# Transformer block with mLSTM, state-space and differential attention branches and gated FFN

A Trainium2 kernel in Tile, and a series of changes to it. Each change is traced through the code, then its result is given.

The kernel normalises and modulates its input into `hlat` and `hctx`, then runs three branches (mLSTM, state-space and differential attention), merges them through tanh gates into `zacc`, and finishes with an output projection and a gated FFN. Projections use high and low float32r halves, which `split` makes for the weights, and accumulate in PSUM tiles from `psl` and `pss`. `run` interleaves a main generator with a fill generator, so projections and merges of one branch are written between the steps of another. SBUF tiles come from tagged rings such as `t2` (13 slots), `t3` (9) and `y` (4). Tile derives all semaphores from the reads and writes, and the written order of a tag's tiles fixes the order in which they take slots.

## The inputs

The reference program's inputs, by name, type and shape:

~~~text
x: float32 [1, 512, 1024]
c: float32 [1, 1024]
ctx: float32 [1, 256, 1024]
c_ctx: float32 [1024]
w_mod: float32 [1, 1024, 6144]
b_mod: float32 [1, 6144]
norm1_g: float32 [1, 1024]
norm2_g: float32 [1, 1024]
w_in: float32 [1, 1024, 8224]
m_conv_w: float32 [1, 3, 1024]
m_conv_b: float32 [1, 1024]
m_igate_b: float32 [1, 2, 4]
m_fgate_b: float32 [1, 2, 4]
m_norm_g: float32 [1, 512]
a_qnorm_g: float32 [1, 64]
a_knorm_g: float32 [1, 64]
a_lambda: float32 [1, 4, 64]
a_subln_g: float32 [1, 128]
s_conv_w: float32 [1, 3, 1024]
s_conv_b: float32 [1, 1024]
s_dt_bias: float32 [1, 2, 8]
s_a_log: float32 [1, 2, 8]
s_d: float32 [1, 8]
s_norm_g: float32 [1, 512]
w_branch_m: float32 [1, 512, 1024]
w_branch_a: float32 [1, 512, 1024]
w_branch_s: float32 [1, 512, 1024]
w_out: float32 [1, 1024, 1024]
w_up: float32 [1, 1024, 5632]
ffn_conv_w: float32 [1, 3, 5632]
w_down: float32 [1, 2816, 1024]
~~~

## The kernel

This version passes the check below. Parts that the changes do not touch are left out, as marked.

~~~python
import math
from contextlib import ExitStack
import numpy as np
import concourse.bass as bass
import concourse.tile as tile
from concourse import mybir
from concourse.masks import make_identity
F32 = mybir.dt.float32
F32R = mybir.dt.float32r
I32 = mybir.dt.int32
AF = mybir.ActivationFunctionType
ALU = mybir.AluOpType
AX = mybir.AxisListType
PSUM = bass.MemoryType.PSUM
P = 128
D = 1024
NK = D // P
T = 512
TC = 256
NT = T + TC
FF = 2816
NF = FF // P
EPS = 1e-6
NEG = -1.0e30
LAM_INIT = 0.8 - 0.6 * math.exp(0.0)
C_QM, C_KM, C_VM, C_OM, C_GM = 0, 512, 1024, 1536, 2048
C_AQ, C_AK, C_AV, C_Z, C_X = 2064, 2576, 3088, 3600, 4112
C_B, C_C, C_DT, C_G = 4624, 4880, 5136, 5152
R_BM, R_MCW, R_MCB, R_SCW, R_SCB = 0, 48, 72, 80, 104
R3_MN, R3_SN, R3_SUB, R3_G = 4, 8, 12, 16
def build(tc, a, out):
    nc = tc.nc
    V, S, G, PE = nc.vector, nc.scalar, nc.gpsimd, nc.tensor
    es = ExitStack()
    def pool(name, bufs, space=None):
        kw = {"space": space} if space is not None else {}
        return tc.tile_pool(name=name, bufs=bufs, **kw)
    cst = es.enter_context(pool("cst", 1))
    wp = es.enter_context(pool("wp", 2))
    pl_pool = es.enter_context(pool("pl", 1, PSUM))
    ps_pool = []
    def open_ps(nps, nsc):
        if ps_pool:
            ps_pool.pop().close()
        st = ExitStack()
        ps_pool.append(st)
        st.tl = st.enter_context(pool("ps", nps, PSUM)) if nps else None
        st.sc = st.enter_context(pool("sc", nsc, PSUM)) if nsc else None
    open_ps(4, 0)
    lane = [None]
    turn = [0]
    NBK = (2, 2)
    def psl():
        w = lane[0]
        if w is None:
            turn[0] = (turn[0] + 1) % 4
            w = (0, 1, 0, 1)[turn[0]]
        return pl_pool.tile([P, 512], F32, tag="pl%d" % w, name="pl%d" % w, bufs=NBK[w])
    def pss():
        if ps_pool[0].tl is None:
            return psl()
        return ps_pool[0].tl.tile([P, 512], F32, tag="ps", name="psx")
    def mm(o, l, r, start=True, stop=True):
        return PE.matmul(o, l, r, start=start, stop=stop)
    def tt(eng, o, x, y, op):
        eng.tensor_tensor(out=o, in0=x, in1=y, op=op)
    def stt(o, x, sc, y, op0, op1):
        V.scalar_tensor_tensor(out=o, in0=x, scalar=sc, in1=y, op0=op0, op1=op1)
    def ts(eng, o, x, s1, s2=None, op0=ALU.mult, op1=ALU.add):
        if s2 is None:
            eng.tensor_scalar(out=o, in0=x, scalar1=s1, scalar2=None, op0=op0)
        else:
            eng.tensor_scalar(out=o, in0=x, scalar1=s1, scalar2=s2, op0=op0, op1=op1)
    def act(o, x, f, bias=None, scale=None, accum=None):
        kw = {}
        if bias is not None:
            kw["bias"] = bias
        if scale is not None:
            kw["scale"] = scale
        if accum is not None:
            kw["accum_out"] = accum
        return S.activation(o, x, f, **kw)
    mrow = cst.tile([P, 256], F32, name="mrow")
    ident = cst.tile([P, P], F32, name="ident")
    make_identity(nc, ident)
    identr = cst.tile([P, P], F32R, name="identr")
    V.tensor_copy(identr, ident)
    I2 = cst.tile([P, 64], F32R, name="I2")
    tt(V, I2, ident[:, 0:64], ident[:, 64:128], ALU.add)
    masks = cst.tile([P, 2, P], F32, name="masks")
    G.memset(masks, 0.0)
    G.affine_select(out=masks[:, 0, :], in_=masks[:, 0, :], compare_op=ALU.is_ge, fill=NEG, base=0,
                    pattern=[[1, P]], channel_multiplier=-1)
    G.affine_select(out=masks[:, 1, :], in_=masks[:, 1, :], compare_op=ALU.is_ge, fill=NEG, base=0,
                    pattern=[[-1, P]], channel_multiplier=1)
    rsn = [0]
    def rstd(o, ssq, n, inv):
        rsn[0] += 1
        tg = "rs%d" % (rsn[0] % 3)
        x = cst.tile([P, 80], F32, tag=tg, name=tg, bufs=1)
        x, t = x[:, 0:n], x[:, 40:40 + n]
        ts(V, x, ssq, inv, EPS, ALU.mult, ALU.add)
        ts(V, o.bitcast(I32), x.bitcast(I32), -0.5, 1597463007.0, ALU.mult, ALU.add)
        ts(V, x, x, -0.5)
        for _ in range(3):
            tt(V, t, x, o, ALU.mult)
            tt(V, t, t, o, ALU.mult)
            stt(o, t, 1.5, o, ALU.add, ALU.mult)
    MT = cst.tile([P, 4, NK, 2], F32, name="MT")
    A1 = cst.tile([P, NK, 2], F32, name="A1")
    A2 = cst.tile([P, NK], F32, name="A2")
    scl = cst.tile([P, NK, 32], F32, name="scl")
    PT = cst.tile([P, 3, P], F32, name="PT")
    ssq2 = cst.tile([P, 4, 4], F32, name="ssq2")
    rsq2 = cst.tile([P, 4], F32, name="rsq2")
    lamcol = cst.tile([P, 4], F32, name="lamcol")
    subcol = cst.tile([P, 1], F32, name="subcol")
    gcol = cst.tile([P, 8], F32, name="gcol")
    NG = cst.tile([P, 16], F32, name="NG")
    def run(main, n_main=1, fill=(), n_fill=0, hp=0, lanes=False):
        main, fill = iter(main), iter(fill)
        done = i = 0
        while True:
            lane[0] = 1 if lanes else None
            with tc.high_priority(hp) if hp else ExitStack():
                end = next(main, "end") == "end"
            if end:
                break
            lane[0] = 0 if lanes else None
            i += 1
            while done < n_fill * i / n_main:
                if next(fill, "end") == "end":
                    done = n_fill
                    break
                done += 1
        for _ in fill:
            pass
        lane[0] = None
    sp = [0]
    def split(hi, lo, src):
        S.copy(hi, src)
        sp[0] += 1
        tt(G if sp[0] % 3 == 0 else V, lo, src, hi.bitcast(F32), ALU.subtract)
    def wpiece(w, k0, nk, c0, nc_):
        r = wp.tile([P, 1024], F32, tag="wr", name="wr", bufs=2).rearrange("p (k c) -> p k c", c=nc_)
        lo = wp.tile([P, 1024], F32R, tag="wl", name="wl", bufs=4).rearrange("p (k c) -> p k c", c=nc_)
        nc.sync.dma_start(r, w.rearrange("(k p) c -> p k c", p=P)[:, k0:k0 + nk, c0:c0 + nc_])
        hi = wp.tile([P, 1024], F32R, tag="wh", name="wh", bufs=4).rearrange("p (k c) -> p k c", c=nc_)
        split(hi, lo, r)
        return hi, lo
    w_in = a["w_in"][0]
    def wcol(c0):
        return wpiece(w_in, 0, NK, c0, P)
    def wblk(w, c0):
        return [wpiece(w, 0, 4, c0, 256), wpiece(w, 4, 4, c0, 256)]
    def proj_part(w, pl, pc, ks):
        hi, lo = w
        for k in ks:
            for n, (wt, v) in enumerate(((hi, 0), (hi, 1), (lo, 0))):
                st, sp_ = k == 0 and n == 0, k == NK - 1 and n == 2
                if pl is not None:
                    mm(pl, wt[:, k, :], hlat[v][:, k, :], st, sp_)
                if pc is not None:
                    mm(pc[:, 0:TC], wt[:, k, :], hctx[v][:, k, :], st, sp_)
    def proj_cm(w, lat=True, ctxt=False):
        pl = psl() if lat else None
        pc = psl() if ctxt else None
        proj_part(w, pl, pc, range(NK))
        return pl, pc
    pre = {}
    def proj_w(c0, lat=True, ctxt=False):
        return pre.pop(c0) if c0 in pre else proj_cm(wcol(c0), lat, ctxt)
    NS, NE, HP1, EX = 2, 3, 0, 3
    W = D // NS
    KW, QW = W // P, W // 256
    xp = es.enter_context(pool("xp", 1))
    hp = es.enter_context(pool("hp", 1))
    hlat = [hp.tile([P, NK, T], F32R, tag="hl%d" % v, name="hl%d" % v) for v in range(2)]
    hct = hp.tile([P, 2, NK, TC], F32R, tag="hc", name="hct")
    hctx = [hct[:, v] for v in range(2)]
    last = [None, None]
    def mod_cols(s, slot, m):
        tp = pss()
        for c in range(2):
            PE.transpose(out=tp[:, c * P:(c + 1) * P], in_=m[:, c * P:(c + 1) * P], identity=ident)
        for c in range(2):
            tt(V, MT[:, slot].rearrange("p (q c) r -> p q c r", c=2)[:, :, c, :],
               tp[:, c * P:(c + 1) * P].rearrange("p (q r) -> p q r", r=32)[:, :, 0:2],
               PT[:, 0, s * 8:s * 8 + 8].rearrange("p (q c) -> p q c", c=2)[:, :, c:c + 1].broadcast_to([P, 4, 2]), ALU.add)
    def mod_bc(s, bm, m, dst, mul=1.0):
        G.memset(bm, 0.0)
        for q in range(4):
            nc.sync.dma_start(bm[32 * q:32 * q + 1, :], a["b_mod"][0:1, s * D + q * 256:s * D + (q + 1) * 256])
        tt(V, m, m, bm, ALU.add)
        for q in range(4):
            ps = pss()
            mm(ps[:, 0:256], ident[:, 32 * q:32 * q + 1].broadcast_to([P, P]), m)
            act(dst[:, q * 256:(q + 1) * 256], ps[:, 0:256], AF.Copy, scale=mul)
    wgs = ExitStack()
    wgp = wgs.enter_context(pool("wgp", 1))
    with pool("ph0", 1) as p0:
        crow = p0.tile([32, P], F32, name="crow")
        nc.sync.dma_start(crow[0:8, :], a["c"][0].rearrange("(r c) -> r c", c=P))
        nc.sync.dma_start(crow[8:16, :], a["c_ctx"].rearrange("(r c) -> r c", c=P))
        wv = w_in.rearrange("(k p) c -> p k c", p=P)
        wgr = wgp.tile([P, NK, 32], F32, name="wgr")
        nc.sync.dma_start(wgr[:, :, 0:16], wv[:, :, C_GM:C_GM + 16])
        nc.sync.dma_start(wgr[:, :, 16:32], wv[:, :, C_DT:C_DT + 16])
        xs = p0.tile([P, 6, D], F32, name="xs")
        for i in range(3):
            src = a["ctx"][0] if i == 0 else a["x"][0, (i - 1) * 256:i * 256]
            nc.sync.dma_start(xs[:, 2 * i:2 * i + 2, :], src.rearrange("(j p) c -> p j c", p=P))
            if i == 0:
                nc.sync.dma_start(crow[16:24, :], a["norm1_g"][0].rearrange("(r c) -> r c", c=P))
                nc.sync.dma_start(crow[24:32, :], a["norm2_g"][0].rearrange("(r c) -> r c", c=P))
        V.memset(scl, 0.0)
        tp = pss()
        PE.transpose(out=tp[:, 0:32], in_=crow, identity=ident[0:32, 0:32])
        act(scl[:, :, 0:2], tp[:, 0:16].rearrange("p (r k) -> p k r", r=2), AF.Silu)
        V.tensor_copy(NG, tp[:, 16:32])
        ssq = p0.tile([P, 6], F32, name="ssq")
        rs = p0.tile([P, 6], F32, name="rs")
        xT = p0.tile([P, NK, NT], F32, name="xT")
        for i in range(3):
            for t in (2 * i, 2 * i + 1):
                junk = p0.tile([P, D], mybir.dt.bfloat16, tag="junk", name="junk", bufs=1)
# ... lines 227 to 230 left out
            for k in range(0, NK, 2):
                tp = pss()
                for n in range(4):
                    PE.transpose(out=tp[:, n * P:(n + 1) * P], in_=xs[:, 2 * i + n % 2, (k + n // 2) * P:(k + n // 2 + 1) * P],
                                 identity=ident)
                o = xT[:, k:k + 2, i * 256:(i + 1) * 256]
                if k % 4:
                    V.tensor_copy(o, tp.rearrange("p (k c) -> p k c", k=2))
                else:
                    S.copy(o, tp.rearrange("p (k c) -> p k c", k=2))
        wg = wgp.tile([P, NK, P], F32, name="wg")
        wgh = wgp.tile([P, NK, P], F32R, name="wgh")
        wgl = wgp.tile([P, NK, P], F32R, name="wgl")
        V.memset(wg, 0.0)
        prm = p0.tile([P, 3, P], F32, name="prm")
        V.memset(prm[:, 2, :], 0.0)
        V.memset(prm[96:128, 0, :], 0.0)
        def prow(which, r0, src):
            G.dma_start(prm[r0:r0 + src.shape[0], which, :], src)
        def rows(name):
            x = a[name][0]
            if len(x.shape) == 1:
                return x.rearrange("(r c) -> r c", c=P)
            return x.rearrange("k (r c) -> (k r) c", c=P)
        def grow(r, off, src):
            G.dma_start(prm[r:r + 1, 2, :].rearrange("o (d x) -> o d x", x=32)[:, off // 32:off // 32 + 2,
                                                                               off % 32:off % 32 + src.shape[2]], src)
        prow(0, R_BM, rows("b_mod"))
        prow(0, R_MCW, rows("m_conv_w"))
        prow(0, R_MCB, rows("m_conv_b"))
# ... lines 261 to 273 left out
        def pt(w):
            tp = pss()
            PE.transpose(out=tp[:, 0:P], in_=prm[:, w, :], identity=ident)
            V.tensor_copy(PT[:, w, :], tp[:, 0:P])
        for d in range(2):
            V.tensor_copy(wg[:, :, 32 * d:32 * d + 4], wgr[:, :, d * 8:d * 8 + 4])
# ... lines 280 to 282 left out
        def h_part(n):
            ps = pss() if n else psl()
            for k in range(NK):
                r = p0.tile([P, 2, W], F32, tag="wm", name="wm", bufs=20 // QW // 2)
# ... lines 287 to 294 left out
            R = 64 * QW
            m = p0.tile([P, 256], F32, tag="xw", name="msb", bufs=3)
# ... lines 297 to 346 left out
    def proj_tm(w, t):
        pl = psl()
        h_, t0 = (hctx, t) if t < 2 else (hlat, t - 2)
        tsl = slice(t0 * P, (t0 + 1) * P)
        for k in range(NK):
            hi, lo = w[k // 4]
            for n, (wt, v) in enumerate(((hi, 0), (lo, 0), (hi, 1))):
                mm(pl[:, 0:256], h_[v][:, k, tsl], wt[:, k % 4, :], k == 0 and n == 0, k == NK - 1 and n == 2)
        return pl[:, 0:256]
    def conv3(o, u, n, w0, w1, w2, b=None):
        if b is None:
            act(o, u, AF.Copy, scale=w1) if not hasattr(w1, "shape") else act(o, u, AF.Identity, scale=w1)
        else:
            act(o, u, AF.Identity, scale=w1, bias=b)
        stt(o[:, 1:n], u[:, 0:n - 1], w0, o[:, 1:n], ALU.mult, ALU.add)
        stt(o[:, 0:n - 1], u[:, 1:n], w2, o[:, 0:n - 1], ALU.mult, ALU.add)
    def pcol(which, r):
        return PT[:, which, r:r + 1]
# ... lines 365 to 372 left out
    def zx(name):
        return xp.tile([P, T], F32, tag="zx", name=name, bufs=8)
    zacc = [zx("zacc") for _ in range(NK)]
    def t2(dt=F32):
        return up.tile([P, 512], dt, tag="t2", name="t2", bufs=13)
    def t3(dt=F32):
        return up.tile([P, 780], dt, tag="t3", name="t3", bufs=9)
    def c4(dt=F32):
        return up.tile([P, 1040], dt, tag="c4", name="c4", bufs=2)
    def xw():
        return up.tile([P, 256], F32, tag="xw", name="xw", bufs=3)
    def ybuf():
        return yp.tile([P, 1024], F32R, tag="y", name="y", bufs=4)
    def ytile():
        y_ = ybuf()
        return y_[:, 0:T], y_[:, T:2 * T]
    def junk(n):
        return up.tile([P, 256], mybir.dt.bfloat16, tag="jk", name="jk", bufs=2)[:, 0:n]
    def sm(n):
        return up.tile([P, 40], F32, tag="sm", name="sm", bufs=9)[:, 0:n]
    def v3(x, c, n=None):
        return (x if n is None else x[:, 0:n]).rearrange("p (j c) -> p j c", c=c)
    def to_cm(y, col):
        tp = pss()
        for j in range(4):
            PE.transpose(out=tp[:, j * P:(j + 1) * P], in_=y[:, j, :], identity=ident)
        hi, lo = ytile()
        act(hi, tp, AF.Identity, scale=col)
        stt(lo, tp, col, hi.bitcast(F32), ALU.mult, ALU.subtract)
        return hi, lo
    def conv_b(o, u, n, wrow, brow, ci):
        conv3(o, u, n, pcol(0, wrow + ci), pcol(0, wrow + 8 + ci), pcol(0, wrow + 16 + ci), pcol(0, brow + ci))
    TA = t3()[:, 0:NT].rearrange("p (t c) -> p t c", c=P)
    TB = v3(t2(), P)
    DEC = t2()[:, 0:384].rearrange("p (a b) -> p a b", b=6)
    NM2 = t2(F32R)
    dbc = up.tile([P, 8], F32, name="dbc")
    G.dma_start(dbc, a["s_d"].broadcast_to([P, 8]))
    def lam_prep():
        lp = xw().rearrange("p (j f) -> p j f", f=64)
        G.dma_start(lp, a["a_lambda"].rearrange("o j f -> o (j f)").broadcast_to([P, 256]).rearrange("p (j f) -> p j f", f=64))
        lv = lp.rearrange("p (i j) f -> p i j f", j=2)
        lq = up.tile([P, P], F32, tag="kw", name="lq", bufs=4).rearrange("p (i f) -> p i f", f=64)
        tt(V, lq, lv[:, :, 0, :], lv[:, :, 1, :], ALU.mult)
        V.tensor_reduce(out=lamcol[:, 0:2], in_=lq, op=ALU.add, axis=AX.X)
        act(lamcol[:, 0:2], lamcol[:, 0:2], AF.Exp)
        tt(V, lamcol[:, 2:3], lamcol[:, 1:2], lamcol[:, 0:1], ALU.subtract)
        ts(V, lamcol[:, 2:3], lamcol[:, 2:3], -LAM_INIT, None, ALU.add)
    def gate_rows():
        H = slice(64, 128)
        L_ = slice(0, 64)
        I_ = t3()[0:64, 0:NT]
        X = t3()[:, 0:NT]
# ... lines 426 to 429 left out
        E = t3()[:, 0:NT]
# ... lines 431 to 433 left out
        U = t3()[:, 0:NT]
        ts(V, U[H], E[H], 1.0, None, ALU.add)
        LN = t3()[:, 0:NT]
# ... lines 437 to 443 left out
        L = t3()[0:64, 0:NT]
# ... lines 445 to 447 left out
        LD = t3()[0:64, 0:NT]
# ... lines 449 to 456 left out
        F = t3()[0:64, 0:NT]
        M = t3()[0:64, 0:NT]
        def scan(o, d0, d1, init, op0, op1):
            V.tensor_tensor_scan(out=o, data0=d0, data1=d1, initial=init, op0=op0, op1=op1)
# ... lines 461 to 467 left out
        def t6(x):
            return x.rearrange("p (t c) -> p t c", c=P)
# ... lines 470 to 476 left out
        NM = t3()[0:64, 0:NT]
# ... lines 478 to 503 left out
        on = up.tile([P, P], F32, tag="kw", name="on", bufs=4)[0:64]
# ... lines 505 to 519 left out
    KSC = 128.0 ** -0.5
    SEQ_T = ((0, 1, 2, 3, 4), (1, 0, 5, 4, 3))
    SEG = ((0, TC), (TC, NT))
    def conv_all(o, pl, pc, wrow, brow, ci):
        conv_b(o[:, 0:TC], pc[:, 0:TC], TC, wrow, brow, ci)
        conv_b(o[:, TC:NT], pl, T, wrow, brow, ci)
    def m_proj(hq, st):
        st["q"], st["k"], st["v"] = [], [], []
        def vals():
            for _ in range(2 - len(st["v"])):
                v = v3(t3(), 130)
                G.memset(v[:, :, 128:130], 1.0)
                st["v"].append(v)
        if hq == 0:
            vals()
        for hh in range(2):
            h = 2 * hq + hh
            pl, _ = proj_w(C_QM + h * P)
            q = t2()
            conv_b(q, pl, T, R_MCW, R_MCB, h)
            st["q"].append(q)
            yield
            pl, pc = proj_w(C_KM + h * P, True, True)
            k = t3()[:, 0:NT]
            conv_all(k, pl, pc, R_MCW, R_MCB, 4 + h)
            st["k"].append(k)
            yield
        if hq:
            for x in st["q"] + st["k"]:
                act(x, x, AF.Silu)
        w = wblk(w_in, C_VM + hq * 256)
        vals()
        for t in range(6):
            pt = proj_tm(w, t)
            for hh in range(2):
                S.copy(st["v"][hh][:, t, 0:P], pt[:, hh * P:(hh + 1) * P])
            if t % 2:
                yield
    def m_core(hq, st, ys):
        hb = [v3(t2(), P) for _ in range(2)]
        sq = sm(8)
        for hh in range(2):
# ... lines 562 to 571 left out
            for i in range(5):
                for d in range(2):
                    t = SEQ_T[d][i]
                    kw = up.tile([P, P], F32, tag="kw", name="kw", bufs=4)
# ... lines 576 to 636 left out
    def s_proj(g, st):
        xT_ = []
        for ct in range(2):
            pl, pc = proj_cm(wcol(C_X + g * 256 + ct * P), True, True)
            x = t3()[:, 0:NT]
            conv_all(x, pl, pc, R_SCW, R_SCB, g * 2 + ct)
            xT_.append(x)
            yield
        pl, pc = proj_cm(wcol(C_B + g * P), True, True)
        BT = st["B"] = t3()[:, 0:NT]
        conv_all(BT, pl, pc, R_SCW, R_SCB, 4 + g)
        yield
        pl, _ = proj_cm(wcol(C_C + g * P))
        CT = st["C"] = t2()
        conv_b(CT, pl, T, R_SCW, R_SCB, 6 + g)
        for x in xT_ + [BT, CT]:
            act(x, x, AF.Silu)
        yield
        st["x"] = []
        st["Bk"] = v3(t3(), P, 768)
        for x in xT_ + [BT]:
            dst = st["Bk"] if x is BT else v3(t3(), P, 768)
            if x is not BT:
                st["x"].append(dst)
            for t0, n in ((0, 4), (4, 2)):
                tp = psl()
                for t in range(n):
                    PE.transpose(out=tp[:, t * P:(t + 1) * P], in_=x[:, (t0 + t) * P:(t0 + t + 1) * P], identity=ident)
                S.copy(dst[:, t0:t0 + n, :], v3(tp, P, n * P))
        yield
    def s_core(g, st, ys):
# ... lines 668 to 717 left out
        for j in range(4):
# ... lines 719 to 731 left out
            for ct in range(2):
                cs = slice(ct * P, (ct + 1) * P)
                xd = up.tile([P, P], F32, tag="kw", name="xd", bufs=4)
# ... lines 735 to 747 left out
        yield
    def a_proj(p, st):
        for nm_, c0, tl, mk in (("k", C_AK, range(6), t3), ("q", C_AQ, range(2, 6), t2), ("v", C_AV, range(6), t3)):
            w = wblk(w_in, c0 + p * 256)
            if p == 1 and nm_ != "q":
                mk = lambda: ybuf().bitcast(F32)
            dst = [v3(mk(), P, len(tl) * P) for _ in range(2)]
            st[nm_] = dst
            for t in tl:
                pt = proj_tm(w, t)
                for hh in range(2):
                    S.copy(dst[hh][:, t - tl[0], :], pt[:, hh * P:(hh + 1) * P])
                yield
    def a_prep(p, st):
        sq = sm(40)
        parts = []
        for hh in range(2):
            parts += [(st["q"][hh], 0, 4, 0, True, hh * 20), (st["k"][hh], 0, 2, 1, False, hh * 20 + 8),
                      (st["k"][hh], 2, 4, 1, True, hh * 20 + 12)]
        for src, t0, n, wch, _, c0 in parts:
            x = src[:, t0:t0 + n, :].rearrange("p t (i c) -> p (t i) c", c=64)
            j2 = t2()[:, 0:n * P]
            act(j2, src[:, t0:t0 + n, :].rearrange("p t c -> p (t c)"), AF.Square)
            V.tensor_reduce(out=sq[:, c0:c0 + 2 * n], in_=v3(j2, 64), op=ALU.add, axis=AX.X)
            tt(G, x, x, gqk[:, wch, :].unsqueeze(1).broadcast_to([P, 2 * n, 64]), ALU.mult)
            yield
        rstd(sq, sq, 40, 1.0 / 64)
        for src, t0, n, wch, rot, c0 in parts:
            x = src[:, t0:t0 + n, :].rearrange("p t (i c) -> p (t i) c", c=64)
            tt(V, x, x, sq[:, c0:c0 + 2 * n].unsqueeze(2).broadcast_to([P, 2 * n, 64]), ALU.mult)
            if not rot:
                yield
                continue
            j2 = t2()
            xv = src[:, t0:t0 + n, :].rearrange("p t (i x w f) -> p t i x w f", i=2, x=2, w=2)
            jv = j2.rearrange("p (t i x w f) -> p t i x w f", t=4, i=2, x=2, w=2)
            sv = rope[:, :, 1, :].rearrange("p t (x w f) -> p t x w f", x=2, w=2)
            for i in range(2):
                for w in range(2):
                    tt(V, jv[:, :, i, :, w, :], xv[:, :, i, :, 1 - w, :], sv[:, :, :, w, :], ALU.mult)
            xx = src[:, t0:t0 + n, :].rearrange("p t (i c) -> p t i c", c=64)
            tt(G, xx, xx, rope[:, :, 0, :].unsqueeze(2).broadcast_to([P, 4, 2, 64]), ALU.mult)
            x1_ = src[:, t0:t0 + n, :].rearrange("p t c -> p (t c)")
            tt(V, x1_, x1_, j2, ALU.add)
            yield
    def a_keys(st):
        st["k2"] = []
        for hh in range(2):
            kf = st["k"][hh]
            k2 = [t3(F32R)[:, 0:NT] for _ in range(2)]
            for t0, n in ((0, 4), (4, 2)):
                for i in range(2):
                    ev = t2(F32R)[:, 0:n * P].rearrange("p (t r c) -> p t r c", t=n, r=2)
                    src = kf[:, t0:t0 + n, i * 64:(i + 1) * 64]
                    V.tensor_copy(ev[:, :, 0, :], src)
                    tt(V, ev[:, :, 1, :], src, ev[:, :, 0, :].bitcast(F32), ALU.subtract)
                    tp = psl().bitcast(F32R)
                    for t in range(n):
                        PE.transpose(out=tp[:, t * P:(t + 1) * P], in_=ev[:, t].rearrange("p r c -> p (r c)"), identity=identr)
                    S.copy(k2[i][:, t0 * P:(t0 + n) * P], tp[:, 0:n * P])
                    yield
            st["k2"].append(k2)
    LAG = 2
    def a_core(p, st, of):
        so = sm(8)
        def queries(hh, j):
            e = t2(F32R).rearrange("p (v i r c) -> p v i r c", v=2, i=2, r=2)
            src = st["q"][hh][:, j, :].rearrange("p (i c) -> p i c", i=2).unsqueeze(2).broadcast_to([P, 2, 2, 64])
            V.tensor_copy(e[:, 0], src)
            tt(V, e[:, 1], src, e[:, 0].bitcast(F32), ALU.subtract)
            tp = psl().bitcast(F32R)
            for n in range(4):
                PE.transpose(out=tp[:, n * P:(n + 1) * P], in_=e[:, n // 2, n % 2].rearrange("p r c -> p (r c)"), identity=identr)
            q_ = t2(F32R)
            S.copy(q_, tp)
            return v3(q_, P)
        def scores(hh, j, q2):
            k2 = st["k2"][hh]
            mx = sm(8)
            pr = [(t3() if i == 0 or p == 1 else c4())[:, 0:768] for i in range(2)]
            for i in range(2):
                sc = ps_pool[0].sc.tile([P, 1024], F32, tag="sc", name="sc")
                for c0, c1 in ((0, 512), (512, 768)):
                    for v in range(2):
                        mm(sc[:, c0:c1], q2[:, 2 * v + i, :], k2[i][:, c0:c1], v == 0, v == 1)
                V.tensor_reduce(out=mx[:, i:i + 1], in_=sc[:, 0:768], op=ALU.max, axis=AX.X, negate=True)
                act(pr[i], sc[:, 0:768], AF.Exp, bias=mx[:, i:i + 1], scale=1.0, accum=mx[:, 2 + i:3 + i])
            V.reciprocal(mx[:, 4:6], mx[:, 2:4])
            stt(mx[:, 6:7], mx[:, 2:3], lamcol[:, 2:3], mx[:, 5:6], ALU.mult, ALU.mult)
            stt(pr[0], pr[1], mx[:, 6:7], pr[0], ALU.mult, ALU.add)
            return pr[0], mx
        def values(hh, j, p0, mx):
            pt_ = v3(t3(), P, 768)
            for t0, n in ((0, 4), (4, 2)):
                tp = psl()
                for t in range(n):
                    PE.transpose(out=tp[:, t * P:(t + 1) * P], in_=p0[:, (t0 + t) * P:(t0 + t + 1) * P], identity=ident)
                S.copy(pt_[:, t0:t0 + n, :], v3(tp, P, n * P))
            yield
            av = psl()
            for t in range(6):
                mm(av[:, 0:P], pt_[:, t, :], st["v"][hh][:, t, :], t == 0, t == 5)
            oo = of[hh][:, j, :]
            act(oo, av[:, 0:P], AF.Identity, scale=mx[:, 4:5])
            act(junk(P), oo, AF.Square, accum=so[:, hh * 4 + j:hh * 4 + j + 1])
        todo = [(hh, j) for hh in range(2) for j in range(4)]
        q2 = queries(*todo[0])
        prev = []
        for n, hj in enumerate(todo):
            nxt = queries(*todo[n + 1]) if n + 1 < 8 else None
            prev.append(hj + scores(*hj, q2))
            yield
            if len(prev) > LAG:
                yield from values(*prev.pop(0))
            q2 = nxt
        for x in prev:
            yield
            yield from values(*x)
        rstd(so, so, 8, 1.0 / P)
        for hh in range(2):
            tt(V, of[hh], of[hh], so[:, hh * 4:hh * 4 + 4].unsqueeze(2).broadcast_to([P, 4, P]), ALU.mult)
        yield
    def gates(b, dst):
        for dt in range(NK):
            gl_, _ = proj_cm(wcol(C_G + b * D + dt * P))
            act(dst[:, dt, :], gl_, AF.Tanh, scale=0.5)
            yield
    def merge(b, wname, ys, first, zh=None, zl=None, sg_all=None):
        wv = a[wname][0]
        for dt in range(NK):
            if sg_all is None:
                gl_, _ = proj_cm(wcol(C_G + b * D + dt * P))
                sg = t2()
                act(sg, gl_, AF.Tanh, scale=0.5)
                yield
            else:
                sg = sg_all[:, dt, :]
            if dt % 2 == 0:
                wb = wpiece(wv, 0, 4, dt * P, 256)
            pp = psl()
            cs = slice((dt % 2) * P, (dt % 2 + 1) * P)
            for k in range(4):
                for n, (wt, yt) in enumerate(((wb[0], ys[k][0]), (wb[0], ys[k][1]), (wb[1], ys[k][0]))):
                    mm(pp, wt[:, k, cs], yt, k == 0 and n == 0, k == 3 and n == 2)
            if first:
                stt(zacc[dt], sg, 1.0, pp, ALU.add, ALU.mult)
            else:
                stt(sg, sg, 1.0, pp, ALU.add, ALU.mult)
                tt(G if zh is None else V, zacc[dt], zacc[dt], sg, ALU.add)
            if zh is not None:
                split(zh[dt], zl[dt], zacc[dt])
            yield
    def chain(*gs):
        for g_ in gs:
            yield from g_
    def weave(g_, h_, n):
        for _ in g_:
            yield
            yield from take(h_, n)
        yield from h_
    def take(g_, n):
        for _ in range(n):
            if next(g_, "end") == "end":
                return
            yield
    def mods(s, rt, m, then=None):
        ps = pss()
        for k in range(NK):
            for h in range(2):
                r = rt()
                nc.sync.dma_start(r, a["w_mod"][0, k * P:(k + 1) * P, s * D + h * T:s * D + (h + 1) * T])
                for q in range(2):
                    mm(ps[64 * h + 32 * q:64 * h + 32 * q + 32, 0:256], scl[:, k, :], r[:, q * 256:(q + 1) * 256], k == 0, k == NK - 1)
            if k % 2:
                yield
        if m is None:
            m = xw()
        S.copy(m, ps[:, 0:256])
        if then is not None:
            then(m)
    ym, ysd, ya = [], [], []
    m0, m1, s0, s1, a0, a1 = ({} for _ in range(6))
    NP_M, NB_M, NP_S, NB_S, NP_A, NR = 7, 15, 5, 11, 16, 13
    run(m_proj(0, m0), NP_M, gate_rows(), NR)
    run(m_core(0, m0, ym), NB_M, m_proj(1, m1), NP_M)
    run(m_core(1, m1, ym), NB_M, s_proj(0, s0), NP_S)
    lam_prep()
    run(s_core(0, s0, ysd), NB_S, chain(s_proj(1, s1), merge(0, "w_branch_m", ym, True)), 16 + NP_S)
    run(s_core(1, s1, ysd), NB_S, a_proj(0, a0), NP_A)
    rope = t2().rearrange("p (t i c) -> p t i c", t=4, i=2)
    nc.sync.dma_start(rope, a["rope"])
    gqk = up.tile([P, P], F32, tag="kw", name="gqk", bufs=4).rearrange("p (i c) -> p i c", i=2)
    G.dma_start(gqk[:, 0, :], a["a_qnorm_g"].broadcast_to([P, 64]))
    G.dma_start(gqk[:, 1, :], a["a_knorm_g"].broadcast_to([P, 64]))
    ts(V, gqk[:, 0, :], gqk[:, 0, :], 0.125)
    of0 = [v3(t2(), P) for _ in range(2)]
    run(chain(a_prep(0, a0), a_keys(a0)), 20, weave(merge(2, "w_branch_s", ysd, False), mods(2, t2, mrow), 1), 20)
    open_ps(0, 2)
    run(a_core(0, a0, of0), 17, weave(a_proj(1, a1), mods(3, t2, None, lambda m: mod_cols(3, 2, m)), 1), 20)
    of1 = [v3(t2(), P) for _ in range(2)]
    sga = hp.tile([P, NK, T], F32, tag="hc", name="sga")
    mb = c4()[:, 0:D]
    def of_cm(ofs):
        for o_ in ofs:
            ya.append(to_cm(o_, subcol))
            yield
    run(chain(a_prep(1, a1), a_keys(a1), of_cm(of0), a_core(1, a1, of1)), 39,
        weave(gates(1, sga), mods(4, t2, None, lambda m: mod_cols(4, 3, m)), 1), 18, 1000, True)
    mod_bc(2, xw(), mrow, mb, 0.5)
    open_ps(4, 0)
    run(of_cm(of1))
    zh_ = [t2(F32R) for _ in range(8)]
    zl_ = [t3(F32R)[:, 0:T] for _ in range(8)]
    run(merge(1, "w_branch_a", ya, False, zh_, zl_, sga))
    x1 = [[None, None] for _ in range(4)]
    for half in range(2):
        for j in range(4):
            x1[j][half] = zx("x1")
            nc.sync.dma_start(x1[j][half], a["x"][0, j * P:(j + 1) * P, half * 512:(half + 1) * 512])
    stt(A2, MT[:, 3, :, 0], 1.0, NG[:, 8:16], ALU.add, ALU.mult)
    h2h, h2l = [hp.tile([P, NK, T], F32R, tag="hl%d" % v, name="h2%d" % v) for v in range(2)]
    xn = hp.tile([P, 4, D], F32, tag="hc", name="xn")
    def norm2(half, nt):
        js = (2 * half, 2 * half + 1)
        hs = slice(half * 256, half * 256 + 256)
        rs2 = rsq2[:, 2 * half:2 * half + 2]
        V.tensor_reduce(out=rs2, in_=ssq2[:, js[0]:js[0] + 2, :], op=ALU.add, axis=AX.X)
# ... lines 975 to 978 left out
        for k in range(NK):
            tp = pss() if half else psl()
            for n, j in enumerate(js):
                PE.transpose(out=tp[:, n * P:(n + 1) * P], in_=xn[:, j, k * P:(k + 1) * P], identity=ident)
            t_ = nt()
            act(h2h[:, k, hs], tp[:, 0:256], AF.Identity, scale=A2[:, k:k + 1], bias=MT[:, 2, k, 0:1])
            ts(V, t_, tp[:, 0:256], A2[:, k:k + 1], MT[:, 2, k, 0:1], ALU.mult, ALU.add)
            tt(G if k % 2 else V, h2l[:, k, hs], t_, h2h[:, k, hs].bitcast(F32), ALU.subtract)
    wo = {}
    for blk, js in ((0, (0, 1, 2, 3)), (1, (0, 1, 2, 3)), (2, (0, 1)), (3, (0, 1)), (2, (2, 3)), (3, (2, 3))):
        if blk not in wo:
            wo[blk] = wblk(a["w_out"][0], blk * 256)
        w = wo[blk]
        for j in js:
            ps = pss()
            for k in range(NK):
                hi, lo = w[k // 4]
                for n, (zt, wt) in enumerate(((zh_, hi), (zh_, lo), (zl_, hi))):
                    mm(ps[:, 0:256], zt[k][:, j * P:(j + 1) * P], wt[:, k % 4, :], k == 0 and n == 0, k == NK - 1 and n == 2)
            t_ = xw()
            xc = x1[j][blk // 2][:, (blk % 2) * 256:(blk % 2 + 1) * 256]
            tt(V, t_, ps[:, 0:256], mb[:, blk * 256:(blk + 1) * 256], ALU.mult)
            tt(V, xc, xc, t_, ALU.add)
            act(junk(256), xc, AF.Square, accum=ssq2[:, j, blk:blk + 1])
        if blk == 2 and js[0] == 2:
            with tc.high_priority(1000):
                norm2(0, lambda: t2()[:, 0:256])
    br.close()
    ys_.close()
    fp = es.enter_context(pool("fp", 1))
    def ft():
        return fp.tile([P, T], F32, tag="ft", name="ft", bufs=4)
    def up_mm(ps, w, cs):
        hi, lo = w
        for k in range(NK):
            for n, (wt, ht) in enumerate(((hi, h2h), (hi, h2l), (lo, h2h))):
                mm(ps[:, cs], wt[:, k, :], ht[:, k, cs], k == 0 and n == 0, k == NK - 1 and n == 2)
    def w_up(f, ct):
        return wpiece(a["w_up"][0], 0, NK, ct * FF + f * P, P)
    def fcol(r):
        return PT[:, 1, r:r + 1] if r < 128 else PT[:, 2, r - 128:r - 127]
    first = [(f, ct) for f in range(2) for ct in range(2)]
    fw = []
    for x in first:
        sp[0] = 2
        fw.append(w_up(*x))
    fps = [psl() for _ in first]
    for half in range(2):
        if half:
            with tc.high_priority(1000):
                norm2(1, lambda: ft()[:, 0:256])
        for ps, w in zip(fps, fw):
            up_mm(ps, w, slice(half * 256, half * 256 + 256))
    fa = es.enter_context(pool("fa", 1))
    ah = fa.tile([P, NF, T], F32R, name="ah")
    al = fa.tile([P, NF, T], F32R, name="al")
    fc = hp.tile([P, 4, D], F32, tag="hc", name="fc")
    m5 = [0]
    def wm5():
        m5[0] += 1
        return fc[:, 2 + m5[0] // 2 % 2, (m5[0] % 2) * T:(m5[0] % 2 + 1) * T]
    md = mods(5, wm5, mrow)
    for f in range(NF):
        cv = []
        for ct in range(2):
            if f < 2:
                ps = fps[2 * f + ct]
            else:
                ps = psl()
                up_mm(ps, w_up(f, ct), slice(0, T))
            t_ = ft()
            c = ct * NF + f
            conv3(t_, ps, T, fcol(c), fcol(44 + c), fcol(88 + c))
            cv.append(t_)
        act(cv[1], cv[1], AF.Silu)
        tt(V, cv[0], cv[0], cv[1], ALU.mult)
        split(ah[:, f, :], al[:, f, :], cv[0])
        if f > 3:
            next(md, None)
    mb = fc[:, 0, :]
    mod_bc(5, fc[:, 1, 0:256], mrow, mb)
    for half in range(2):
        parts = [(j, 0, 512, pss()) for j in range(4 - half)]
        if half:
            parts += [(3, 0, 256, pss()), (3, 256, 512, psl())]
        for f0 in range(0, NF, 2):
            hi, lo = wpiece(a["w_down"][0], f0, 2, half * 512, 512)
            for j, c0, c1, po in parts:
                js = slice(j * P, (j + 1) * P)
                for k in range(2):
                    f = f0 + k
                    for n, (at, wt) in enumerate(((ah, hi), (ah, lo), (al, hi))):
                        mm(po[:, 0:c1 - c0], at[:, f, js], wt[:, k, c0:c1], f == 0 and n == 0, f == NF - 1 and n == 2)
        for j, c0, c1, po in parts:
            t_ = ft()[:, 0:c1 - c0]
            c = slice(half * 512 + c0, half * 512 + c1)
            tt(V, t_, po[:, 0:c1 - c0], mb[:, c], ALU.mult)
            tt(V, t_, t_, x1[j][half][:, c0:c1], ALU.add)
            nc.sync.dma_start(out[0, j * P:(j + 1) * P, c], t_)
    ps_pool.pop().close()
    es.close()
_INS = ['x', 'c', 'ctx', 'c_ctx', 'w_mod', 'b_mod', 'norm1_g', 'norm2_g', 'w_in', 'm_conv_w', 'm_conv_b', 'm_igate_b',
        'm_fgate_b', 'm_norm_g', 'a_qnorm_g', 'a_knorm_g', 'a_lambda', 'a_subln_g', 's_conv_w', 's_conv_b', 's_dt_bias',
        's_a_log', 's_d', 's_norm_g', 'w_branch_m', 'w_branch_a', 'w_branch_s', 'w_out', 'w_up', 'ffn_conv_w', 'w_down']
def _consts():
    pos = np.arange(T)
# ... lines 1085 to 1098 left out
def kernel(**inputs):
    import concourse.bacc as bacc
    from concourse.bass_utils import run_bass_kernel_spmd
    nc = bacc.Bacc("TRN2", target_bir_lowering=False, num_devices=1)
    feeds = {n: np.ascontiguousarray(inputs[n]) for n in _INS}
    feeds.update(_consts())
    arrays, aps = {}, {}
    for n, v in feeds.items():
        arrays[f"in_{n}_dram"] = v
        aps[n] = nc.dram_tensor(f"in_{n}_dram", v.shape, mybir.dt.from_np(v.dtype), kind="ExternalInput").ap()
    out = nc.dram_tensor("out_0_dram", (1, T, D), F32, kind="ExternalOutput").ap()
    with tile.TileContext(nc, schedule_with_timeline_sim=True) as tc:
        build(tc, aps, out)
    r = run_bass_kernel_spmd(nc, [arrays], core_ids=[0])
    return r.results[0]["out_0_dram"]
~~~

## The check

Each version is built for the chip and then run in the instruction-level simulator with its race detector on. The run must end, and the outputs must be finite and agree with the reference within bounds. A version can fail by a data race (a PSUM bank conflict among them), a semaphore race, a deadlock, NaN or inf, wrong values, a read of memory that it has not written, or a refusal by the build. The simulator fills memory that was never written with NaN and refuses most reads of bytes that still belong to an earlier tile. Tile gives a tile its slot at its first write; tiles of one tag take their slots in the order in which the code first writes them, while other ready work may be reordered; a deadlock over slots is found when the kernel is built.

## Change 1, to the kernel above

This one passes the check and is taken as given; a later change starts from it.

~~~diff
--- before.py
+++ after.py
@@ -82,6 +82,8 @@
         return S.activation(o, x, f, **kw)
     mrow = cst.tile([P, 256], F32, name="mrow")
     ident = cst.tile([P, P], F32, name="ident")
+    ones = cst.tile([P, 1], F32, name="ones")
+    V.memset(ones, 1.0)
     make_identity(nc, ident)
     identr = cst.tile([P, P], F32R, name="identr")
     V.tensor_copy(identr, ident)
@@ -179,19 +181,7 @@
     hct = hp.tile([P, 2, NK, TC], F32R, tag="hc", name="hct")
     hctx = [hct[:, v] for v in range(2)]
     last = [None, None]
-    def mod_cols(s, slot, m):
-        tp = pss()
-        for c in range(2):
-            PE.transpose(out=tp[:, c * P:(c + 1) * P], in_=m[:, c * P:(c + 1) * P], identity=ident)
-        for c in range(2):
-            tt(V, MT[:, slot].rearrange("p (q c) r -> p q c r", c=2)[:, :, c, :],
-               tp[:, c * P:(c + 1) * P].rearrange("p (q r) -> p q r", r=32)[:, :, 0:2],
-               PT[:, 0, s * 8:s * 8 + 8].rearrange("p (q c) -> p q c", c=2)[:, :, c:c + 1].broadcast_to([P, 4, 2]), ALU.add)
-    def mod_bc(s, bm, m, dst, mul=1.0):
-        G.memset(bm, 0.0)
-        for q in range(4):
-            nc.sync.dma_start(bm[32 * q:32 * q + 1, :], a["b_mod"][0:1, s * D + q * 256:s * D + (q + 1) * 256])
-        tt(V, m, m, bm, ALU.add)
+    def mod_bc(m, dst, mul=1.0):
         for q in range(4):
             ps = pss()
             mm(ps[:, 0:256], ident[:, 32 * q:32 * q + 1].broadcast_to([P, P]), m)
@@ -910,21 +900,30 @@
             if next(g_, "end") == "end":
                 return
             yield
-    def mods(s, rt, m, then=None):
-        ps = pss()
-        for k in range(NK):
-            for h in range(2):
+    def mods(s, rt, at, then):
+        for h in range(2):
+            ac = at()
+            G.memset(ac, 0.0)
+            nc.sync.dma_start(ac[0:1, :], a["b_mod"][0:1, s * D + h * T:s * D + (h + 1) * T])
+            for k in range(NK):
                 r = rt()
                 nc.sync.dma_start(r, a["w_mod"][0, k * P:(k + 1) * P, s * D + h * T:s * D + (h + 1) * T])
-                for q in range(2):
-                    mm(ps[64 * h + 32 * q:64 * h + 32 * q + 32, 0:256], scl[:, k, :], r[:, q * 256:(q + 1) * 256], k == 0, k == NK - 1)
-            if k % 2:
+                stt(ac, r, scl[:, k, 0:1], ac, ALU.mult, ALU.add)
                 yield
-        if m is None:
-            m = xw()
-        S.copy(m, ps[:, 0:256])
-        if then is not None:
-            then(m)
+            then(h, ac)
+    def to_row(h, ac):
+        ps = pss()
+        for q in range(2):
+            r0 = 64 * h + 32 * q
+            mm(ps[r0:r0 + 32, 0:256], ones.broadcast_to([P, 32]), ac[:, q * 256:(q + 1) * 256])
+        S.copy(mrow[64 * h:64 * h + 64], ps[64 * h:64 * h + 64, 0:256])
+    def to_col(slot):
+        def f(h, ac):
+            ps = pss()
+            for c in range(4):
+                mm(ps[:, c:c + 1], ac[:, c * P:(c + 1) * P], ones)
+            V.tensor_copy(MT[:, slot, 4 * h:4 * h + 4, 0], ps[:, 0:4])
+        return f
     ym, ysd, ya = [], [], []
     m0, m1, s0, s1, a0, a1 = ({} for _ in range(6))
     NP_M, NB_M, NP_S, NB_S, NP_A, NR = 7, 15, 5, 11, 16, 13
@@ -932,8 +931,8 @@
     run(m_core(0, m0, ym), NB_M, m_proj(1, m1), NP_M)
     run(m_core(1, m1, ym), NB_M, s_proj(0, s0), NP_S)
     lam_prep()
-    run(s_core(0, s0, ysd), NB_S, chain(s_proj(1, s1), merge(0, "w_branch_m", ym, True)), 16 + NP_S)
-    run(s_core(1, s1, ysd), NB_S, a_proj(0, a0), NP_A)
+    run(s_core(0, s0, ysd), NB_S, weave(chain(s_proj(1, s1), merge(0, "w_branch_m", ym, True)), chain(mods(2, t2, t2, to_row)), 1), 32 + NP_S)
+    run(s_core(1, s1, ysd), NB_S, weave(a_proj(0, a0), chain(mods(3, t2, t2, to_col(2)), mods(4, t2, t2, to_col(3))), 1), 2 * NP_A)
     rope = t2().rearrange("p (t i c) -> p t i c", t=4, i=2)
     nc.sync.dma_start(rope, a["rope"])
     gqk = up.tile([P, P], F32, tag="kw", name="gqk", bufs=4).rearrange("p (i c) -> p i c", i=2)
@@ -941,9 +940,9 @@
     G.dma_start(gqk[:, 1, :], a["a_knorm_g"].broadcast_to([P, 64]))
     ts(V, gqk[:, 0, :], gqk[:, 0, :], 0.125)
     of0 = [v3(t2(), P) for _ in range(2)]
-    run(chain(a_prep(0, a0), a_keys(a0)), 20, weave(merge(2, "w_branch_s", ysd, False), mods(2, t2, mrow), 1), 20)
+    run(chain(a_prep(0, a0), a_keys(a0)), 20, merge(2, "w_branch_s", ysd, False), 16)
     open_ps(0, 2)
-    run(a_core(0, a0, of0), 17, weave(a_proj(1, a1), mods(3, t2, None, lambda m: mod_cols(3, 2, m)), 1), 20)
+    run(a_core(0, a0, of0), 17, a_proj(1, a1), 16)
     of1 = [v3(t2(), P) for _ in range(2)]
     sga = hp.tile([P, NK, T], F32, tag="hc", name="sga")
     mb = c4()[:, 0:D]
@@ -952,8 +951,8 @@
             ya.append(to_cm(o_, subcol))
             yield
     run(chain(a_prep(1, a1), a_keys(a1), of_cm(of0), a_core(1, a1, of1)), 39,
-        weave(gates(1, sga), mods(4, t2, None, lambda m: mod_cols(4, 3, m)), 1), 18, 1000, True)
-    mod_bc(2, xw(), mrow, mb, 0.5)
+        weave(gates(1, sga), iter(()), 2), 14, 1000, True)
+    mod_bc(mrow, mb, 0.5)
     open_ps(4, 0)
     run(of_cm(of1))
     zh_ = [t2(F32R) for _ in range(8)]
@@ -1037,7 +1036,8 @@
     def wm5():
         m5[0] += 1
         return fc[:, 2 + m5[0] // 2 % 2, (m5[0] % 2) * T:(m5[0] % 2 + 1) * T]
-    md = mods(5, wm5, mrow)
+    fa5 = iter((fc[:, 1, 0:T], fc[:, 1, T:2 * T]))
+    md = mods(5, wm5, lambda: next(fa5), to_row)
     for f in range(NF):
         cv = []
         for ct in range(2):
@@ -1056,7 +1056,7 @@
         if f > 3:
             next(md, None)
     mb = fc[:, 0, :]
-    mod_bc(5, fc[:, 1, 0:256], mrow, mb)
+    mod_bc(mrow, mb)
     for half in range(2):
         parts = [(j, 0, 512, pss()) for j in range(4 - half)]
         if half:
~~~

## Change 2, to the kernel above

~~~diff
--- before.py
+++ after.py
@@ -82,6 +82,8 @@
         return S.activation(o, x, f, **kw)
     mrow = cst.tile([P, 256], F32, name="mrow")
     ident = cst.tile([P, P], F32, name="ident")
+    ones = cst.tile([P, 1], F32, name="ones")
+    V.memset(ones, 1.0)
     make_identity(nc, ident)
     identr = cst.tile([P, P], F32R, name="identr")
     V.tensor_copy(identr, ident)
@@ -867,21 +869,43 @@
         for hh in range(2):
             tt(V, of[hh], of[hh], so[:, hh * 4:hh * 4 + 4].unsqueeze(2).broadcast_to([P, 4, P]), ALU.mult)
         yield
-    def gates(b, dst):
+    def pair(wv, ys, k0, dt, wb):
+        if dt % 4 == 0:
+            wb[:] = wpiece(wv, k0, 2, dt * P, 512)
+        pp = psl()
+        cs = slice((dt % 4) * P, (dt % 4 + 1) * P)
+        for k in range(2):
+            for n, (wt, yt) in enumerate(((wb[0], ys[k0 + k][0]), (wb[0], ys[k0 + k][1]), (wb[1], ys[k0 + k][0]))):
+                mm(pp, wt[:, k, cs], yt, k == 0 and n == 0, k == 1 and n == 2)
+        return pp
+    def merge_first(b, wname, ys, sg):
+        wb = []
+        for g, dt in [(True, 0), (True, 1), (True, 2), (True, 3), (False, 0), (False, 1), (True, 4), (False, 2), (False, 3),
+                      (True, 5), (False, 4), (False, 5), (True, 6), (False, 6), (True, 7), (False, 7)]:
+            if g:
+                gl_, _ = proj_cm(wcol(C_G + b * D + dt * P))
+                act(sg[:, dt, :], gl_, AF.Tanh, scale=0.5)
+            else:
+                pp = pair(a[wname][0], ys, 0, dt, wb)
+                t_ = t2()
+                stt(t_, sg[:, dt, :], 1.0, pp, ALU.add, ALU.mult)
+                tt(G, zacc[dt], zacc[dt], t_, ALU.add)
+            yield
+    def merge_last(wname, ys, sg, zh, zl):
+        wb = []
+        for dt in range(NK):
+            pp = pair(a[wname][0], ys, 2, dt, wb)
+            stt(sg[:, dt, :], sg[:, dt, :], 1.0, pp, ALU.add, ALU.mult)
+            tt(V, zacc[dt], zacc[dt], sg[:, dt, :], ALU.add)
+            split(zh[dt], zl[dt], zacc[dt])
+            yield
+    def merge(b, wname, ys, first):
+        wv = a[wname][0]
         for dt in range(NK):
             gl_, _ = proj_cm(wcol(C_G + b * D + dt * P))
-            act(dst[:, dt, :], gl_, AF.Tanh, scale=0.5)
-            yield
-    def merge(b, wname, ys, first, zh=None, zl=None, sg_all=None):
-        wv = a[wname][0]
-        for dt in range(NK):
-            if sg_all is None:
-                gl_, _ = proj_cm(wcol(C_G + b * D + dt * P))
-                sg = t2()
-                act(sg, gl_, AF.Tanh, scale=0.5)
-                yield
-            else:
-                sg = sg_all[:, dt, :]
+            sg = t2()
+            act(sg, gl_, AF.Tanh, scale=0.5)
+            yield
             if dt % 2 == 0:
                 wb = wpiece(wv, 0, 4, dt * P, 256)
             pp = psl()
@@ -893,9 +917,7 @@
                 stt(zacc[dt], sg, 1.0, pp, ALU.add, ALU.mult)
             else:
                 stt(sg, sg, 1.0, pp, ALU.add, ALU.mult)
-                tt(G if zh is None else V, zacc[dt], zacc[dt], sg, ALU.add)
-            if zh is not None:
-                split(zh[dt], zl[dt], zacc[dt])
+                tt(G, zacc[dt], zacc[dt], sg, ALU.add)
             yield
     def chain(*gs):
         for g_ in gs:
@@ -926,6 +948,7 @@
         if then is not None:
             then(m)
     ym, ysd, ya = [], [], []
+    NA, EB = 8, 0
     m0, m1, s0, s1, a0, a1 = ({} for _ in range(6))
     NP_M, NB_M, NP_S, NB_S, NP_A, NR = 7, 15, 5, 11, 16, 13
     run(m_proj(0, m0), NP_M, gate_rows(), NR)
@@ -951,14 +974,15 @@
         for o_ in ofs:
             ya.append(to_cm(o_, subcol))
             yield
-    run(chain(a_prep(1, a1), a_keys(a1), of_cm(of0), a_core(1, a1, of1)), 39,
-        weave(gates(1, sga), mods(4, t2, None, lambda m: mod_cols(4, 3, m)), 1), 18, 1000, True)
+    rest = weave(merge_first(1, "w_branch_a", ya, sga), mods(4, t2, None, lambda m: mod_cols(4, 3, m)), 1)
+    run(chain(a_prep(1, a1), a_keys(a1), of_cm(of0)), 22, take(rest, NA), NA, 1000, True)
+    run(a_core(1, a1, of1), 17 - EB, rest, 21 - NA, 1000, True)
     mod_bc(2, xw(), mrow, mb, 0.5)
     open_ps(4, 0)
     run(of_cm(of1))
     zh_ = [t2(F32R) for _ in range(8)]
     zl_ = [t3(F32R)[:, 0:T] for _ in range(8)]
-    run(merge(1, "w_branch_a", ya, False, zh_, zl_, sga))
+    run(merge_last("w_branch_a", ya, sga, zh_, zl_))
     x1 = [[None, None] for _ in range(4)]
     for half in range(2):
         for j in range(4):
~~~

The change splits the `w_branch_a` merge into `merge_first`, run beside the second attention pass, and `merge_last`, and adds a `ones` tile. Two things are to be checked: whether `ya[0]` and `ya[1]` exist before `pair` first indexes them from `rest`, and whether the `t_` tiles of `merge_first` get `t2` slots in written order beside those of `a_core` and `mods`.

`merge_first` lists gates 0 to 3 before `(False, 0)`, and `weave` puts one `mods` step after each. Steps 1 to 8 of `rest` are these four gates and the four yields of `mods`. `take(rest, NA)` with `NA` = 8 stops there and does not advance `rest` further. In the same run `of_cm(of0)` ends the main chain, after `a_keys` has read the `k` buffers, and appends `ya[0]` and `ya[1]`. Step 9, the first `pair`, is drawn inside the run of `a_core(1, a1, of1)`, so both entries exist. `merge_last` indexes 2 and 3 after `run(of_cm(of1))`.

All 16 `r` tiles of `mods` are written in the first run. Beside `a_core`, in written order, `t2` then holds two `q`, two `of1`, one `e`, up to two `q_` and one `t_`: at most eight of 13 slots. Each `t_` is freed by the `tt` into `zacc[dt]` on the next line. Its inputs are a gate listed earlier and a `pair` over `ya` tiles already written, so it waits for no later `t2` tile. The `ones` tile is written once and feeds none of this.

Verdict: it passes the check.

Result: the version passed the check.

## Change 3, on top of change 1

~~~diff
--- before.py
+++ after.py
@@ -133,6 +133,7 @@
             while done < n_fill * i / n_main:
                 if next(fill, "end") == "end":
                     done = n_fill
+                    lanes = False
                     break
                 done += 1
         for _ in fill:
@@ -917,6 +918,12 @@
             r0 = 64 * h + 32 * q
             mm(ps[r0:r0 + 32, 0:256], ones.broadcast_to([P, 32]), ac[:, q * 256:(q + 1) * 256])
         S.copy(mrow[64 * h:64 * h + 64], ps[64 * h:64 * h + 64, 0:256])
+    def to_all(dst):
+        def f(h, ac):
+            ps = pss()
+            mm(ps, ones.broadcast_to([P, P]), ac)
+            S.copy(dst[:, h * T:(h + 1) * T], ps)
+        return f
     def to_col(slot):
         def f(h, ac):
             ps = pss()
~~~

The change makes `run` drop its lane assignment once the fill generator is exhausted, and defines a helper `to_all`. Two things are to be checked: whether the main generator's `psl` tiles, then alternating between `pl0` and `pl1`, always find a slot that earlier work releases, and whether the emitted program is independent of `to_all` as defined here.

`gates` yields 8 times, and its `weave` with an empty iterator adds no step. With `n_fill` = 14 and `n_main` = 39 the ninth `next(fill, "end")` is made at i = 23, because 14*23/39 is 8.26. `a_prep`, `a_keys` and `of_cm` yield 12, 8 and 2 times, so this is the first yield of `a_core`. From there `lane[0]` is `None`, and `psl` alternates `pl0` and `pl1`, two slots each.

In `queries` and `values` every `psl` tile is emptied by an `S.copy` or an `act` written before the next `psl` call. The `pl0` tiles ahead of them are those of `gates`: each sums over `hlat` and weights and is emptied by its `act` into `sga`, needing no tile of `a_core`. Both tags therefore find slots that earlier work frees.

`def to_all(dst)` only binds a name. Its inner `f` would emit instructions when `mods` reaches `then(h, ac)`, and the calls of `mods` pass `to_row`, `to_col(2)`, `to_col(3)` and `to_row`. No tile or instruction comes from the helper.

Verdict: it passes the check.

Result: the version passed the check.

## Change 4, to the kernel above

~~~diff
--- before.py
+++ after.py
@@ -941,9 +941,9 @@
     G.dma_start(gqk[:, 1, :], a["a_knorm_g"].broadcast_to([P, 64]))
     ts(V, gqk[:, 0, :], gqk[:, 0, :], 0.125)
     of0 = [v3(t2(), P) for _ in range(2)]
-    run(chain(a_prep(0, a0), a_keys(a0)), 20, weave(merge(2, "w_branch_s", ysd, False), mods(2, t2, mrow), 1), 20)
+    run(chain(a_prep(0, a0), a_keys(a0)), 20, merge(2, "w_branch_s", ysd, False), 16)
     open_ps(0, 2)
-    run(a_core(0, a0, of0), 17, weave(a_proj(1, a1), mods(3, t2, None, lambda m: mod_cols(3, 2, m)), 1), 20)
+    run(a_core(0, a0, of0), 17, a_proj(1, a1), 16)
     of1 = [v3(t2(), P) for _ in range(2)]
     sga = hp.tile([P, NK, T], F32, tag="hc", name="sga")
     mb = c4()[:, 0:D]
~~~

The change removes the `mods(2, ...)` and `mods(3, ...)` generators from two fills and sets those fill counts to 16. Two things are to be checked: whether `mrow` holds modulation 2 when `mod_bc(2, xw(), mrow, mb, 0.5)` reads it, and whether `MT[:, 2]` is written before `norm2` uses it as a bias.

`mods` ends with `S.copy(m, ps[:, 0:256])`, and in `mods(2, t2, mrow)` that `m` is `mrow`. This copy puts modulation 2 into `mrow`, and the diff deletes the generator that holds it. The fill count of 16 plays no part, since `run` drains its fill with `for _ in fill`. `mod_bc(2, xw(), mrow, mb, 0.5)` still follows. It clears `bm`, loads four rows of `b_mod`, and then executes `tt(V, m, m, bm, ALU.add)`, which reads all of `mrow`. `mods(5, wm5, mrow)`, the next `mods` that fills it, stands far below. The read meets a tile that nothing has filled.

`MT[:, 2]` was written by `mod_cols(3, 2, m)` at the end of `mods(3, ...)`, also deleted, while `norm2` uses `MT[:, 2, k, 0:1]` as a bias. That second fault comes later: `norm2` starts from `ssq2`, which sums squares of `xc`, and `xc` contains a product with `mb`, the output of `mod_bc`.

Neither modulation is computed elsewhere in the pass, so a chip would return wrong values too. The read of `mrow` is refused first.

Verdict: it reads memory that it has not written, or goes out of bounds.

Result: the version read memory that it had not written, or went out of bounds.

~~~text
RuntimeError: Attempt to read data for sbuf tensor mrow_67 (id: 6) accessed memory that's uninitialized
~~~

## Change 5, on top of change 2

This one passes the check and is taken as given; later changes start from it.

~~~diff
--- before.py
+++ after.py
@@ -82,8 +82,6 @@
         return S.activation(o, x, f, **kw)
     mrow = cst.tile([P, 256], F32, name="mrow")
     ident = cst.tile([P, P], F32, name="ident")
-    ones = cst.tile([P, 1], F32, name="ones")
-    V.memset(ones, 1.0)
     make_identity(nc, ident)
     identr = cst.tile([P, P], F32R, name="identr")
     V.tensor_copy(identr, ident)
~~~

## Change 6, on top of change 5

~~~diff
--- before.py
+++ after.py
@@ -972,9 +972,9 @@
         for o_ in ofs:
             ya.append(to_cm(o_, subcol))
             yield
-    rest = weave(merge_first(1, "w_branch_a", ya, sga), mods(4, t2, None, lambda m: mod_cols(4, 3, m)), 1)
-    run(chain(a_prep(1, a1), a_keys(a1), of_cm(of0)), 22, take(rest, NA), NA, 1000, True)
-    run(a_core(1, a1, of1), 17 - EB, rest, 21 - NA, 1000, True)
+    run(of_cm(of0))
+    run(chain(a_prep(1, a1), a_keys(a1), a_core(1, a1, of1)), 37,
+        weave(merge_first(1, "w_branch_a", ya, sga), mods(4, t2, None, lambda m: mod_cols(4, 3, m)), 1), 22, 1000, True)
     mod_bc(2, xw(), mrow, mb, 0.5)
     open_ps(4, 0)
     run(of_cm(of1))
~~~

The change runs `of_cm(of0)` before `a_prep(1, a1)` and joins the two following runs into one, with the whole of `merge_first` and `mods` as fill. Two things are to be checked: whether `of_cm(of0)` can obtain `y` buffers given those held by `a1`'s `k` and `v`, and whether `t_` in `merge_first` and `ev` in `a_keys` can take `t2` slots in written order without a circular wait.

`yp` has four `y` slots. `a_proj(1, a1)` calls `ybuf()` twice for `k` and twice for `v`, so all four are taken where `run(of_cm(of0))` is written. `v` is read until the end of `a_core(1, ...)`, and `k` until `a_keys(a1)`, which now both stand later. The `act(hi, tp, ...)` of `to_cm` must wait for `a_keys` to finish with a `k` tile.

`a_keys` could overtake that wait, were it not for the fill. Step 9 of the `weave` is the first `pair`. With counts 22 and 37 it is drawn at i = 14, as 22*14/37 is 8.32. Main yields 13 to 20 are the eight `ev` tiles, so the first `t_` stands after two `ev` and before six, which read the rest of one `k` and all of the other.

The circle closes: the `y` tile waits for `k`; `k` waits for the third `ev`; that `ev` must be written after `t_` in `t2`; `t_` waits for `pp`; and `pp` multiplies by `ya[0]`, the tile waiting for `y`. Free `t2` slots do not help. `zacc` never finishes, so `x1` gets no `zx` slot.

Verdict: it deadlocks.

Result: the version deadlocked.

~~~text
DeadlockException: Deadlock detected!
Tile x1_7330 (needed by I-7331, InstDMACopy from kernel.py::988) is waiting for a slot of tag 'zx' of pool 'xp' (bufs=8); all of that tag's slots are held by zacc_646, zacc_647, zacc_648, zacc_649, zacc_650, zacc_651, zacc_652, zacc_653.
Tile y_6180 (needed by I-6181, InstActivation from kernel.py::82) is waiting for a slot of tag 'y' (without tag= or offset=, a tile's tag is its name) of pool 'yp' (bufs=4); all of that tag's slots are held by y_5254, y_5255, y_5899, y_5900.
Tile wh_6873 (needed by I-6874, InstTensorCopy from kernel.py::141) is waiting for a slot of tag 'wh' (without tag= or offset=, a tile's tag is its name) of pool 'wp' (bufs=4); all of that tag's slots are held by wh_6479, wh_6537, wh_6683, wh_6756.
[cut]
~~~

## Change 7, on top of change 5

~~~diff
--- before.py
+++ after.py
@@ -878,16 +878,14 @@
         return pp
     def merge_first(b, wname, ys, sg):
         wb = []
-        for g, dt in [(True, 0), (True, 1), (True, 2), (True, 3), (False, 0), (False, 1), (True, 4), (False, 2), (False, 3),
-                      (True, 5), (False, 4), (False, 5), (True, 6), (False, 6), (True, 7), (False, 7)]:
-            if g:
-                gl_, _ = proj_cm(wcol(C_G + b * D + dt * P))
-                act(sg[:, dt, :], gl_, AF.Tanh, scale=0.5)
-            else:
-                pp = pair(a[wname][0], ys, 0, dt, wb)
-                t_ = t2()
-                stt(t_, sg[:, dt, :], 1.0, pp, ALU.add, ALU.mult)
-                tt(G, zacc[dt], zacc[dt], t_, ALU.add)
+        for dt in range(NK):
+            gl_, _ = proj_cm(wcol(C_G + b * D + dt * P))
+            act(sg[:, dt, :], gl_, AF.Tanh, scale=0.5)
+            yield
+            pp = pair(a[wname][0], ys, 0, dt, wb)
+            t_ = t2()
+            stt(t_, sg[:, dt, :], 1.0, pp, ALU.add, ALU.mult)
+            tt(G, zacc[dt], zacc[dt], t_, ALU.add)
             yield
     def merge_last(wname, ys, sg, zh, zl):
         wb = []
@@ -946,7 +944,6 @@
         if then is not None:
             then(m)
     ym, ysd, ya = [], [], []
-    NA, EB = 8, 0
     m0, m1, s0, s1, a0, a1 = ({} for _ in range(6))
     NP_M, NB_M, NP_S, NB_S, NP_A, NR = 7, 15, 5, 11, 16, 13
     run(m_proj(0, m0), NP_M, gate_rows(), NR)
@@ -972,9 +969,9 @@
         for o_ in ofs:
             ya.append(to_cm(o_, subcol))
             yield
-    rest = weave(merge_first(1, "w_branch_a", ya, sga), mods(4, t2, None, lambda m: mod_cols(4, 3, m)), 1)
-    run(chain(a_prep(1, a1), a_keys(a1), of_cm(of0)), 22, take(rest, NA), NA, 1000, True)
-    run(a_core(1, a1, of1), 17 - EB, rest, 21 - NA, 1000, True)
+    run(of_cm(of0))
+    run(chain(a_prep(1, a1), a_keys(a1), a_core(1, a1, of1)), 37,
+        weave(merge_first(1, "w_branch_a", ya, sga), mods(4, t2, None, lambda m: mod_cols(4, 3, m)), 1), 22, 1000, True)
     mod_bc(2, xw(), mrow, mb, 0.5)
     open_ps(4, 0)
     run(of_cm(of1))
~~~

The change makes `merge_first` alternate one gate with one `pair`, runs `of_cm(of0)` first, and joins the two attention runs. Two things are to be checked: whether `t_` in `merge_first` and `ev` in `a_keys` can take `t2` slots in written order without a circular wait, and whether `of_cm(of0)` can obtain `y` buffers given those held by `a1`'s `k` and `v`.

`merge_first` now yields gate 0, then `pair` 0, and `weave` inserts a `mods` step between them, so the first `pair` is step 3 of the fill. With counts 22 and 37 it is drawn at i = 4, because 22*4/37 is 2.38. Four parts of the first loop of `a_prep(1, a1)` are then written. The two `j2` tiles still due there, those of the second loop, and all eight `ev` of `a_keys` come after this `t_` in `t2`. Being of one tag, they are first written only after `t_`. `t_` needs `pp`, and `pp` multiplies by `ys[0]`, which is `ya[0]`.

`yp` has four slots, and `a_proj(1, a1)` filled them with two `k` and two `v`. `run(of_cm(of0))` is written before `a_keys`, the last reader of `k`, and before the `values` that read `v`. The `act` of `to_cm` finds no `y` slot for `ya[0]`.

The circle closes: `ya[0]` waits for a `k` slot, `k` waits for `a_keys`, its `ev` wait behind `t_`, and `t_` waits for `ya[0]`. Weights for later gates pile up in `wh` and `wr`, and `zacc` keeps the eight `zx` slots from `x1`.

Verdict: it deadlocks.

Result: the version deadlocked.

~~~text
DeadlockException: Deadlock detected!
Tile x1_7330 (needed by I-7331, InstDMACopy from kernel.py::985) is waiting for a slot of tag 'zx' of pool 'xp' (bufs=8); all of that tag's slots are held by zacc_646, zacc_647, zacc_648, zacc_649, zacc_650, zacc_651, zacc_652, zacc_653.
Tile y_6180 (needed by I-6181, InstActivation from kernel.py::82) is waiting for a slot of tag 'y' (without tag= or offset=, a tile's tag is its name) of pool 'yp' (bufs=4); all of that tag's slots are held by y_5254, y_5255, y_5899, y_5900.
Tile wh_6621 (needed by I-6622, InstTensorCopy from kernel.py::141) is waiting for a slot of tag 'wh' (without tag= or offset=, a tile's tag is its name) of pool 'wp' (bufs=4); all of that tag's slots are held by wh_6260, wh_6321, wh_6441, wh_6515.
[cut]
~~~
